# A change to a kernel

A Trainium2 kernel in raw Bass. Each change is traced through the code before it is run; then its result is given, and at the end why.

## The inputs

From the reference program:

~~~python
D_MODEL = 1024
BATCH = 1
SEQ = 1024
DEPTH = 2
GRID_W = 64
CTX_LEN = 256
ROPE_BASE = 10000.0
A_HEADS = 4
A_DQK = D_MODEL // (8 * A_HEADS)
A_DV = 2 * A_DQK
A_WIDTH = A_HEADS * A_DV
A_QK = A_HEADS * 2 * A_DQK
Q_BLOCK = 128
B_HEADS = 4
B_DK = D_MODEL // (4 * B_HEADS)
B_DV = D_MODEL // (4 * B_HEADS)
B_WIDTH = B_HEADS * B_DV
B_QK = B_HEADS * B_DK
RET_CHUNK = 128
RET_LOG_GAMMA = tuple(math.log(1.0 - 2.0 ** (-5 - h)) for h in range(B_HEADS))
C_GROUPS = 4
C_WIDTH = D_MODEL // 4
C_GW = C_WIDTH // C_GROUPS
POOL_WINDOWS = (2, 4, 8, 16)
D_WIDTH = D_MODEL // 4
CONV_K = 31
MIX_WIDTH = A_WIDTH + B_WIDTH + C_WIDTH + D_WIDTH
D_FF = ((8 * D_MODEL + 3 * 256 - 1) // (3 * 256)) * 256
COL_SIZES = (A_QK, A_WIDTH, B_QK, B_WIDTH, A_QK, B_QK, B_WIDTH, B_WIDTH, C_WIDTH, 2 * D_WIDTH)
CTX_COLS = A_QK + A_WIDTH + B_QK + B_WIDTH
IN_COLS = sum(COL_SIZES)
kernel_name = 'hybrid_diffusion_parallel_groups'
_drawn_inputs = setup_inputs
def setup_inputs(seed: int = 0) -> dict:
    key = jax.random.key(seed)
    ks = jax.random.split(key, 28)
    L, D = DEPTH, D_MODEL
    def nrm(k, shape, s):
        return jax.random.normal(k, shape, jnp.float32) * s
    def gain(k, shape):
        return 1.0 + 0.1 * jax.random.normal(k, shape, jnp.float32)
    return {
        'x': nrm(ks[0], (BATCH, SEQ, D), 1.0),
        'c': nrm(ks[1], (BATCH, D), 1.0),
        'ctx': nrm(ks[2], (BATCH, CTX_LEN, D), 1.0),
        'c_ctx': nrm(ks[3], (D,), 1.0),
        'w_ada': nrm(ks[4], (L, D, 6 * D), 0.5 * D ** -0.5),
        'b_ada': nrm(ks[5], (L, 6 * D), 0.02),
        'g_pre_mix': gain(ks[6], (L, D)),
        'g_post_mix': gain(ks[7], (L, D)),
        'g_pre_ffn': gain(ks[8], (L, D)),
        'g_post_ffn': gain(ks[9], (L, D)),
        'w_in': nrm(ks[10], (L, D, IN_COLS), D ** -0.5),
        'w_out': nrm(ks[11], (L, MIX_WIDTH, D), MIX_WIDTH ** -0.5),
        'lam_q1': nrm(ks[12], (L, A_DQK), 0.1),
        'lam_k1': nrm(ks[13], (L, A_DQK), 0.1),
        'lam_q2': nrm(ks[14], (L, A_DQK), 0.1),
        'lam_k2': nrm(ks[15], (L, A_DQK), 0.1),
        'g_subln': gain(ks[16], (L, A_DV)),
        'w_pool': nrm(ks[17], (L, C_GROUPS, C_GW, C_GW), C_GW ** -0.5),
        's_pool': 0.5 + 0.1 * jax.random.normal(ks[18], (L, C_WIDTH), jnp.float32),
        'conv_w': nrm(ks[19], (L, CONV_K, 1, D_WIDTH), CONV_K ** -0.5),
        'conv_b': nrm(ks[20], (L, D_WIDTH), 0.02),
        'conv_ln_g': gain(ks[21], (L, D_WIDTH)),
        'conv_ln_b': nrm(ks[22], (L, D_WIDTH), 0.02),
        'w_conv_out': nrm(ks[23], (L, D_WIDTH, D_WIDTH), D_WIDTH ** -0.5),
        'w_ffn_gate': nrm(ks[24], (L, D, D_FF), D ** -0.5),
        'w_ffn_up': nrm(ks[25], (L, D, D_FF), D ** -0.5),
        'w_ffn_down': nrm(ks[26], (L, D_FF, D), D_FF ** -0.5),
    }
def setup_inputs(seed=0):
    import zlib
    import numpy as np
    out = dict(_drawn_inputs(seed))
    spreads = {}
    factors = {'lam_q1': 26.857,
     'lam_k1': 5.361,
     'lam_q2': 8.0,
     'lam_k2': 200.0,
     'conv_b': 8.0,
     'conv_ln_g': 2.724,
     'conv_ln_b': 35.899,
     'g_subln': 3.816,
     's_pool': 3.522}
    for name, (base, spread) in spreads.items():
        noise = np.random.default_rng([zlib.crc32(name.encode()), seed]).standard_normal(out[name].shape)
        drawn = base * np.exp(spread * noise) if base else spread * noise
        out[name] = jnp.asarray(drawn.astype(out[name].dtype))
    for name, factor in factors.items():
        out[name] = (out[name] * factor).astype(out[name].dtype)
    return out
~~~

## The kernel

This version passes the check below. Parts that the changes do not touch are left out, as marked.

~~~python
import math
from contextlib import ExitStack
import numpy as np
import concourse.bass as bass
from concourse import mybir
ALU = mybir.AluOpType
ACT = mybir.ActivationFunctionType
AX = mybir.AxisListType
F32 = mybir.dt.float32
F16 = mybir.dt.float16
P = 128
D = 1024
KD = D // P
LAYERS = 2
CTX, LAT = 256, 1024
TOK = CTX + LAT
NTILE = TOK // P
# ... lines 18 to 23 left out
HB, DK = 4, 64
TAPS, HALF = 31, 15
PADW = HALF + CTX + HALF + LAT + HALF
SEG = ((HALF, 0, CTX), (2 * HALF + CTX, CTX, LAT))
WS, XS = 64.0, 16.0
UNS = 1.0 / (WS * XS)
H, U, G, Y = 0, 8, 16, 24
# ... lines 31 to 45 left out
class Chain:
    def __init__(self, eng, s):
        self.eng, self.s, self.base, self.k = eng, s, 0, 0
    def link(self, ins):
        ins.then_inc(self.s, 1)
        self.k += 1
        self.eng.wait_ge(self.s, self.base + self.k)
# ... lines 53 to 58 left out
def build(nc, a, out):
    with ExitStack() as ctx:
        def sb(name, shape, dt=F32):
            return ctx.enter_context(nc.sbuf_tensor(name, shape, dt))
        def sem(name):
            return ctx.enter_context(nc.semaphore(name))
        R = sb("R", [P, 32, TOK])
        X = sb("X", [P, 4 * PADW])
        stage = sb("stage", [P, 2, KD, P])
        whi = sb("whi", [P, 2, KD, P], F16)
        wlo = sb("wlo", [P, 2, KD, P], F16)
# ... lines 70 to 76 stand in the diff
        vec = sb("vec", [P, LAYERS, 3, 2, 2, KD])
        csil = sb("csil", [P, KD, 2])
        bada = sb("bada", [P, 48])
        tiny = sb("tiny", [P, 44])
        lamv = tiny[:, 8:24]
        rtab = tiny[:, 26:44]
        nhalf = tiny[:, 0:1]
# ... lines 84 to 88 left out
        st8 = sb("st8", [P, 4, 8])
        rl, rinv = st8[:, 3, 0:4], st8[:, 3, 4:8]
        PS = ctx.enter_context(nc.psum_tensor("PS", [P, 8, 512], F32))
# ... lines 92 to 95 left out
        def hlr(row, n, part, c0, w):
            return R16[:, row:row + n, bass.ds(part * TOK + c0, w)]
# ... lines 98 to 104 left out
        def xrow(i):
            return X[:, i * PADW:i * PADW + TOK]
        Xpad = X[:, :].rearrange("p (r t) -> p r t", r=4)
        Gpad = R[:, G:G + 7, :].rearrange("p r t -> p (r t)")[:, 0:6 * PADW].rearrange("p (r t) -> p r t", r=6)
        vtok = X[:, 0:NTILE * 256].rearrange("p (t c) -> p t c", c=256)
        Vst = X[:, 0:NTILE * 256].bitcast(F16).rearrange("p (t h x e) -> p t h x e", t=NTILE, h=HA, x=2)
        Sb = X[:, 2 * PADW:2 * PADW + NTILE * 256].rearrange("p (t c) -> p t c", c=256)
        wpw = SW[:, 0:512].rearrange("p (k e) -> p k e", k=2)
        wpool = SW[:, 512:768].rearrange("p (k e) -> p k e", k=2)
        stk = SW[:, :].bitcast(F16)[:, 0:4 * 352].rearrange("p (j c) -> p j c", j=4)
        Kst = R16[:, G:G + 4, :].rearrange("p r t -> p (r t)").rearrange("p (h t) -> p h t", h=8)
        Qst = R16[:, G + 4:G + 8, :].rearrange("p r t -> p (r t)").rearrange("p (h t) -> p h t", h=8)
# ... lines 117 to 123 stand in the diff
        wtb = [R16[:, row, c0:c0 + 2 * w].rearrange("p (x c) -> p x c", x=2)
               for row, c0, w in ((U + 6, 0, 512), (U + 6, 1024, 512), (U + 6, 2048, 256), (U + 7, 1536, 512))]
        AO = R[:, U + 7, 0:768].rearrange("p (i h e) -> p i h e", i=3, h=HA)
        cross = rtab[:, 0:8]
        wend = rtab[:, 8:16]
        g128 = rtab[:, 16:18]
        PER_LAYER = dict(
# ... lines 131 to 138 stand in the diff
            vt_ps=NTILE, vt_hi=NTILE, vt_done=NTILE, g_tanh=NF, ffn_hi=NF, ffn_lo=NF)
        S = {n: sem(n) for n in
             ("consts smalls b_ada csil c_tanh lam_dots lam_exp ada_used vec_ready small_const w_hi w_lo units "
# ... lines 142 to 162 left out
        def at(name, l):
            return PER_LAYER[name] * l
# ... lines 165 to 182 left out
        UK = gemm_list()
        assert len(UK) == LAYERS * LAYER_UNITS
        def row_lat(l, after_mix=True):
# ... lines 186 to 191 stand in the diff
            return SEG[1:] if first_tok(l) else SEG
        def streams(t0):
            return [(0, CTX, TOK)] if t0 else [(1, 0, CTX), (0, CTX, TOK)]
        def attend_runs(l):
            runs = [("l", CT, NTILE - CT, NTILE)]
# ... lines 197 to 227 left out
        def _(sp):
            sp.dma_start(small[:, :, :], a["small"]).then_inc(S["smalls"], 16)
            sp.dma_start(csil[:, :, :], a["c2"]).then_inc(S["smalls"], 16)
            sp.dma_start(T[:, 0:256], a["lam"]).then_inc(S["smalls"], 16)
            sp.dma_start(bada[:, 0:ADA_FIRST], a["b_ada"][:, 0:ADA_FIRST]).then_inc(S["b_ada"], 16)
            sp.dma_start(ones[:, :], a["ones"]).then_inc(S["smalls"], 16)
            for d in range(KD):
                sp.dma_start(R[:, H + d, :], a["x"][d]).then_inc(S["h_in"], 16)
# ... lines 236 to 242 stand in the diff
                sp.dma_start(ffn_ring[j].rearrange("p (k m) -> p k m", k=KD),
                             a["w_ada"][bass.ds(i + ADA_F0, 1)].rearrange("a p k m -> p (a k) m")
                             ).then_inc(ffn_ring_landed[j], 16)
# ... lines 246 to 260 left out
            for l in range(LAYERS):
# ... lines 262 to 267 left out
                for j in range(2):
                    sp.dma_start(R[:, Y + j, :], a["cnt"][j]).then_inc(S["cd_tab"], 16)
                sp.dma_start(SW[:, :], a["swb"][l]).then_inc(S["cd_tab"], 16)
# ... lines 271 to 318 left out
        def _(pe):
            mm = nc.tensor.matmul
# ... lines 321 to 442 left out
            for i in range(ADA_FIRST):
                pe.wait_ge(ada_landed[i % 8], 32)
                for k in range(KD):
# ... lines 446 to 452 stand in the diff
                u0 = unit0(l, "in")
                pe.wait_ge(S["u_done"], 2 * KD * l + KD)
                pe.wait_ge(S["root"], 4 * l + 1)
# ... lines 456 to 492 left out
                for i, row in enumerate((G, G + 1, G + 4, G + 5)):
                    tr = 0 if i < 2 else t0
                    if i >= 2:
                        pe.wait_ge(S["roped"], at("roped", l) + i - 1)
                    for c0, c1 in spans(tr):
                        last = mm(slot(i % 2, tr)[:, c0 - tr:c1 - tr], perm[:, :], R[:, row, c0:c1],
                                  start=True, stop=True)
                    last.then_inc(S["roped_ps"], 1)
                def tok_turn(i):
                    t = B_ORDER[i]
# ... lines 503 to 585 stand in the diff
                    gemm_unit(u0 + 16 + u, u % 2, KD, U, 0 if u < 2 or u >= 4 else t0)
                    for m, (i, c0, c1) in enumerate(rotary(l)):
                        if i == u - 1:
# ... lines 589 to 638 left out
        def _(act):
            A = nc.scalar.activation
# ... lines 641 to 666 left out
            def modulate(l, norm, t0):
                for d in range(KD):
                    act.wait_ge(S["u_scaled"], KD * (2 * l + norm) + d + 1)
                    row = xrow(2 + d % 2)
                    for st, c0, c1 in streams(t0):
                        last = A(row[:, c0:c1], row[:, c0:c1], ACT.Identity,
                                 scale=vv(l, 0, norm, st, d), bias=vv(l, 1, norm, st, d))
# ... lines 674 to 729 left out
            for l in range(LAYERS):
# ... lines 731 to 735 left out
                def cd_evac(i, j, r):
                    kind, dst = ((ACT.Copy, Gpad[:, 2 + j, :]), (ACT.Tanh, Gpad[:, j, :]), (ACT.Copy, Xpad[:, j, :]))[r]
                    for p0, c0, n in segs(l):
                        last = A(dst[:, p0:p0 + n], slot(j, t0)[:, c0 - t0:c0 - t0 + n], kind,
                                 scale=UNS if r == 0 else UNS * 0.5)
# ... lines 741 to 749 left out
                units(u0 + 6, 4, lambda i, j, r: A(R[:, bass.ds(G + i, 1), :], slot(j), ACT.Copy,
                                                   scale=UNS).then_inc(S["slot_free"], 1))
                units(u0 + 10, 2, lambda i, j, r: A(R[:, G + 4 + i, t0:], slot(j, t0), ACT.Copy,
                                                    scale=UNS).then_inc(S["slot_free"], 1))
                units(u0 + 12, 4, lambda i, j, r: A(R[:, bass.ds(G + 6 + i, 1), t0:], slot(j, t0), ACT.Tanh,
                                                    scale=UNS * 0.5).then_inc(S["gate_tanh"], 1))
                for j in range(2):
                    for c, (c0, c1) in enumerate(sp0):
                        n = j * len(sp0) + c
                        act.wait_ge(S["pool_ps"], at("pool_ps", l) + n + 1)
                        A(hl(Y + 4 + j, 0, c0, c1), PS[:, 6 + n % 2, 0:c1 - c0], ACT.Copy,
                          scale=sm(l, "s_pool", j)).then_inc(S["pool_hi"], 1)
                for j in range(2):
                    act.wait_ge(S["centered"], at("centered", l) + j + 1)
                    A(xrow(j)[:, t0:], R[:, Y + 6 + j, t0:], ACT.Square).then_inc(S["cd_sq"], 1)
                act.wait_ge(S["var_ps"], at("var_ps", l) + 1)
                A(xrow(2)[:, t0:], slot(1, t0), ACT.Sqrt, scale=1.0 / 256, bias=epsv[:, 1:2]).then_inc(S["ln_root"], 1)
                for j in range(2):
                    act.wait_ge(S["zed"], at("zed", l) + j + 1)
                    A(xrow(j)[:, t0:], R[:, Y + 6 + j, t0:], ACT.Tanh, scale=0.5).then_inc(S["zed_tanh"], 1)
                for e in range(2):
                    for c, (c0, c1) in enumerate(sp0):
                        n = e * len(sp0) + c
# ... lines 773 to 799 stand in the diff
                    act.wait_ge(S["units"], u + 1)
                    if v < 4:
                        tr = 0 if v < 2 else t0
                        A(arow(v)[:, tr:TOK], slot(v % 2, tr), ACT.Copy, scale=UNS * XS).then_inc(S["slot_free"], 1)
                    elif v == 5:
                        for j in range(2):
                            A(arow(4 + j), slot(j), ACT.Copy, scale=UNS * XS).then_inc(S["slot_free"], 1)
                    for m, (i, c0, c1) in enumerate(rotary(l)):
                        if i == v - 1:
                            act.wait_ge(S["rot"], at("rot", l) + m + 1)
                            A(arow16(i, 2 * c0, c0 + c1), T[:, 512:512 + c1 - c0], ACT.Copy).then_inc(S["rot_hi"], 1)
                for n, (m, i, j, c0, c1) in enumerate(stacks(l)):
                    if n % 2 == 0:
                        act.wait_ge(S["stk_ps"], at("stk_ps", l) + n + 1)
                        A((Kst, Qst)[i // 2][:, 4 * (i % 2) + j, c0:c1], PS[:, STACK_BANKS[n % 4], 0:c1 - c0],
                          ACT.Copy).then_inc(S["stk_act"], 1)
                for t in range(NTILE):
                    act.wait_ge(S["vt_ps"], at("vt_ps", l) + t + 1)
                    A(Vst[:, t, :, 0, :], PS[:, VALUE_BANKS[t % 4], 0:256].rearrange("p (h e) -> p h e", h=HA),
                      ACT.Copy).then_inc(S["vt_hi"], 1)
                for run, t_first, nt, nk in attend_runs(l):
                    attend(l, run, t_first, nt, nk)
                def out_evac(i, j, r):
                    act.wait_ge(S["sq_used"], i + (KD * (4 * l + 1) - 1))
                    A(xrow(2 + j)[:, t0:], slot(j, t0), ACT.Square, scale=UNS).then_inc(S["sq_ready"], 1)
                    A(R[:, bass.ds(U + i, 1), t0:], slot(j, t0), ACT.Copy, scale=UNS).then_inc(S["slot_free"], 1)
# ... lines 826 to 856 left out
        def _(dve):
            TS, TT, STT = nc.vector.tensor_scalar, nc.vector.tensor_tensor, nc.vector.scalar_tensor_tensor
            RED = nc.vector.tensor_reduce
# ... lines 860 to 1027 left out
            for l in range(LAYERS):
# ... lines 1029 to 1055 left out
                def b_step(first_tap, gate, row0):
                    def f(i, j, r):
                        for x in range(3):
                            tap(3 * i + (first_tap + x))
                        if gate:
                            dve.wait_ge(S["gate_tanh"], at("gate_tanh", l) + i + 1)
                            row = R[:, bass.ds(G + 6 + i, 1), t0:]
# ... lines 1063 to 1081 left out
                for j in range(2):
                    acc = R[:, Y + 6 + j, t0:]
                    own.link(TT(acc, acc, xrow(2)[:, t0:], ALU.mult))
                    TS(acc, acc, sm(l, "ln_g", j), sm(l, "ln_b", j), ALU.mult, ALU.add).then_inc(S["zed"], 1)
                for j in range(2):
                    dve.wait_ge(S["zed_tanh"], at("zed_tanh", l) + j + 1)
                    STT(xrow(j)[:, t0:], xrow(j)[:, t0:], 1.0, R[:, Y + 6 + j, t0:],
                        ALU.add, ALU.mult).then_inc(S["silu"], 1)
                for e in range(2):
                    for c, (c0, c1) in enumerate(sp0):
                        n = e * len(sp0) + c
                        dve.wait_ge(S["pw_hi"], at("pw_hi", l) + n + 1)
                        STT(hl(Y + 6 + e, 1, c0, c1), PS[:, 6 + n % 2, 0:c1 - c0], XS * 0.5,
                            hl(Y + 6 + e, 0, c0, c1), ALU.mult, ALU.subtract).then_inc(S["pw_done"], 1)
                dve.wait_ge(S["b_tab"], at("b_tab", l) + 32)
                for i, row in enumerate((G, G + 1, G + 4, G + 5)):
# ... lines 1098 to 1100 left out
                    for x, (c0, c1) in enumerate(ch):
# ... lines 1102 to 1104 left out
                        if x == len(ch) - 1:
                            last.then_inc(S["roped"], 1)
                        else:
                            own.link(last)
                    dve.wait_ge(S["roped"], at("roped", l) + i + 1)
# ... lines 1110 to 1192 stand in the diff
                    for m, (i, c0, c1) in enumerate(rotary(l)):
                        if i != v - 1:
                            continue
                        w, row = c1 - c0, arow(i)
# ... lines 1197 to 1201 left out
                        TT(T[:, 512:512 + w], row[:, c0:c1], T[:, 0:w], ALU.add).then_inc(S["rot"], 1)
                        dve.wait_ge(S["rot_hi"], at("rot_hi", l) + m + 1)
                        TT(arow16(i, c0 + c1, 2 * c1), T[:, 512:512 + w], arow16(i, 2 * c0, c0 + c1),
                           ALU.subtract).then_inc(S["rot_lo"], 1)
                for n, (m, i, j, c0, c1) in enumerate(stacks(l)):
                    if n % 2:
                        dve.wait_ge(S["stk_ps"], at("stk_ps", l) + n + 1)
                        nc.vector.tensor_copy((Kst, Qst)[i // 2][:, 4 * (i % 2) + j, c0:c1],
                                              PS[:, STACK_BANKS[n % 4], 0:c1 - c0]).then_inc(S["stk_dve"], 1)
                for t in range(NTILE):
                    dve.wait_ge(S["vt_hi"], at("vt_hi", l) + t + 1)
                    TT(Vst[:, t, :, 1, :], PS[:, VALUE_BANKS[t % 4], 0:256].rearrange("p (h e) -> p h e", h=HA),
                       Vst[:, t, :, 0, :], ALU.subtract).then_inc(S["vt_done"], 1)
# ... lines 1215 to 1224 left out
                for q, nf in enumerate(FPARTS):
# ... lines 1226 to 1236 left out
                    def down_evac(i, j, r):
                        if q:
                            dve.wait_ge(S["units"], i + (unit0(l, "down", q) + 1))
                            row = R[:, bass.ds(Y + i, 1), t0:]
# ... lines 1241 to 1253 left out
        def _(pool):
            TT = nc.gpsimd.tensor_tensor
# ... lines 1256 to 1272 left out
            for l in range(LAYERS):
# ... lines 1274 to 1286 left out
                for j in range(2):
# ... lines 1288 to 1295 left out
                    for half, w in ((0, a_), (64, b_)):
                        for p0, c0, n in segs(l):
                            last = TT(R[half:half + 64, Y + 2 + j, c0:c0 + n], w[half:half + 64, p0:p0 + n],
                                      R[half:half + 64, Y + j, c0:c0 + n], ALU.mult)
                    own.link(last)
                    for p0, c0, n in segs(l):
# ... lines 1302 to 1310 stand in the diff
                        TT(st8[:, 2, 0:4], st8[:, 1, 0:4], nhalf[:, 0:1].to_broadcast([P, 4]),
                           ALU.pow).then_inc(S[f"o_pow_{run}{l}"], 1)
                for inst in range(4 * l + 1, 4 * l + (5 if l < LAYERS - 1 else 4)):
                    add_squares(inst, t0)
def _tables():
    f = np.float32
    tok = np.arange(LAT)
    row, col = (tok // 64).astype(f), (tok % 64).astype(f)
# ... lines 1319 to 1340 left out
    dmask = np.zeros((P, 2, HB, P))
    rtab = np.zeros((P, 18))
    for h in range(HB):
# ... lines 1344 to 1350 left out
        rtab[64 * (h % 2):64 * (h % 2) + 64, 16 + h // 2] = gam[h] ** P
    cnt = np.zeros((2, P, TOK))
    for g, w in enumerate((2, 4, 8, 16)):
        for n, c0 in ((CTX, 0), (LAT, CTX)):
# ... lines 1355 to 1362 stand in the diff
    L, k, n = w.shape
    u = w.reshape(L, k // P, P, n // P, P).transpose(0, 3, 2, 1, 4)
    return np.ascontiguousarray(u if order is None else u[:, order])
# ... lines 1366 to 1409 left out
~~~

## The check

Each version is built for the chip and then run in the instruction-level simulator with its race detector on. The run must end, and the outputs must be finite and agree with the reference within bounds. A version can fail by a data race, a semaphore race, a deadlock, NaN or inf, wrong values, a read of memory that it has not written, or a refusal by the build. The simulator fills memory that was never written with NaN and refuses most reads of bytes that still belong to an earlier tile.

## Change 1, to the kernel above

~~~diff
--- before.py
+++ after.py
@@ -70,7 +70,6 @@
         ident = sb("ident", [P, P])
         ones = sb("ones", [P, P])
         perm = sb("perm", [P, P])
-        blockm = sb("blockm", [P, P])
         SW = sb("SW", [P, 768])
         T = sb("T", [P, 1024])
         small = sb("small", [P, LAYERS, SM_W])
@@ -117,7 +116,11 @@
         RB = R[:, 18:20, :].rearrange("p r t -> p (r t)")
         dmask = RB[:, 0:1024].rearrange("p (d h c) -> p d h c", d=2, h=HB)
         pmask = RB[:, 1024:2048].rearrange("p (d h c) -> p d h c", d=2, h=HB)
-        ysum = RB[:, 2048:2560]
+        ycross = RB[:, 2048:2560]
+        ysum = [T[:, 0:512], T[:, 512:1024]]
+        Sf = R[:, Y:Y + 2, :].rearrange("p r t -> p (r t)").rearrange("p (t c) -> p t c", c=256)
+        vw_fwd = SW[:, 0:512]
+        KV_BANKS = ((7, 4), (5, 2))
         P1 = [R[:, U + i, :] for i in range(2)]
         P2 = [R[:, U + 2 + i, :] for i in range(2)]
         Wt = [R[:, U + 4 + i, :] for i in range(2)]
@@ -131,8 +134,8 @@
             cd_tab=64, pads_zero=1, glu=2, conv=TAPS * 4, pooled=2, pool_ps=6, pool_hi=6, pool_done=6,
             mean_ps=1, centered=2, cd_sq=2, var_ps=1, ln_root=1, zed=2, zed_tanh=2, silu=2, pw_ps=6, pw_hi=6, pw_done=6,
             b_tab=32, gate_tanh=4, roped_ps=4, roped=4, d_tab=16,
-            tr_ps=NTILE, v_tok=NTILE, k_tok=NTILE, vw=NTILE - 1, kv_ps=NTILE - 1, state=NTILE,
-            tr2_ps=NTILE - 1, k_tok2=NTILE - 1, vw2=NTILE - 1, kv2_ps=NTILE - 1, state2=NTILE,
+            states_zero=2, tr_ps=NTILE, v_tok=NTILE, k_tok=NTILE, vw=NTILE, kv_ps=NTILE, state=NTILE - 1, kv_fwd=NTILE - 1,
+            state_fwd=NTILE - 1,
             sc_ps=NTILE, masked=NTILE, y_ps=NTILE, y_mid=NTILE, y_sq=NTILE, y_var=NTILE, y_pow=NTILE, y_norm=NTILE,
             yt_ps=NTILE, yb_sum=NTILE, yb_hi=NTILE, yb_done=NTILE,
             a_tab=64, perm_ps=12, rot=12, rot_hi=12, rot_lo=12, stk_ps=48, stk_act=24, stk_dve=24,
@@ -186,6 +189,8 @@
             return CTX if l == LAYERS - 1 else 0
         block = ctx.enter_context(nc.Block())
         B_ORDER = [1, 0] + list(range(NTILE - 1, CT - 1, -1))
+        def fwd_products(i):
+            return sum(t < NTILE - 1 for t in B_ORDER[:i + 1])
         def first_tok(l):
             return CTX if l == LAYERS - 1 else 0
         def segs(l):
@@ -236,7 +241,7 @@
             for i in range(ADA_FIRST):
                 sp.dma_start(R[:, G + i, 0:1024].rearrange("p (k m) -> p k m", k=KD), a["w_ada"][i]
                              ).then_inc(ada_landed[i % 8], 16)
-            for name, dst in (("ident", ident), ("blockm", blockm), ("rtab", rtab)):
+            for name, dst in (("ident", ident), ("rtab", rtab)):
                 sp.dma_start(dst[:, :], a[name]).then_inc(S["consts"], 16)
             def modulation(i, j):
                 sp.wait_ge(S["ada_used"], i + (ADA_F0 - 1))
@@ -446,7 +451,7 @@
                     last = mm(PSF[:, 3072 + 2 * i:3074 + 2 * i], R[:, G + i, k * P:(k + 1) * P],
                               csil[:, k, :], start=(k == 0), stop=(k == KD - 1))
                 last.then_inc(S["ada_used"], 1)
-            pe.wait_ge(S["consts"], 48)
+            pe.wait_ge(S["consts"], 32)
             for l in range(LAYERS):
                 t0 = first_tok(l)
                 sp0 = spans(t0)
@@ -503,83 +508,75 @@
                     if i == 0:
                         pe.wait_ge(S["roped"], at("roped", l) + 4)
                         pe.wait_ge(S["pw_done"], at("pw_done", l) + 2 * len(sp0))
-                    else:
-                        pe.wait_ge(S["k_tok"], at("k_tok", l) + i)
+                    elif i >= 2:
+                        pe.wait_ge(S["k_tok"], at("k_tok", l) + i - 1)
                     for q, row in enumerate((G + 2, G + 3, G, G + 1)):
-                        last = nc.tensor.transpose(PS[:, 6, q * P:(q + 1) * P], R[:, row, t * P:(t + 1) * P], ident[:, :])
+                        last = nc.tensor.transpose(PS[:, (6, 3)[i % 2], q * P:(q + 1) * P], R[:, row, t * P:(t + 1) * P],
+                                                   ident[:, :])
                     last.then_inc(S["tr_ps"], 1)
-                def backward_kv(i):
+                def products(i):
                     pe.wait_ge(S["vw"], at("vw", l) + i + 1)
                     pe.wait_ge(S["k_tok"], at("k_tok", l) + i + 1)
-                    pe.wait_ge(S["state"], at("state", l) + i + 1)
-                    for q in range(2):
-                        last = mm(PS[:, 7, q * P:(q + 1) * P], T[:, (i % 2) * 256 + q * P:(i % 2) * 256 + (q + 1) * P],
-                                  T[:, 512 + (i % 2) * 256 + q * P:512 + (i % 2) * 256 + (q + 1) * P],
-                                  start=True, stop=True)
+                    if i >= 2:
+                        pe.wait_ge(S["state"], at("state", l) + i - 1)
+                        pe.wait_ge(S["kv_fwd"], at("kv_fwd", l) + fwd_products(i - 2))
+                    for dr, vw in enumerate((T[:, 512:1024], vw_fwd)):
+                        for q in range(2):
+                            if (i < NTILE - 1, B_ORDER[i] < NTILE - 1)[dr]:
+                                last = mm(PS[:, KV_BANKS[dr][i % 2], q * P:(q + 1) * P],
+                                          T[:, (i % 2) * 256 + q * P:(i % 2) * 256 + (q + 1) * P],
+                                          vw[:, (i % 2) * 256 + q * P:(i % 2) * 256 + (q + 1) * P], start=True, stop=True)
                     last.then_inc(S["kv_ps"], 1)
                 tok_turn(0)
                 for i in range(NTILE):
                     if i + 1 < NTILE:
                         tok_turn(i + 1)
-                        backward_kv(i)
+                    products(i)
                 tq = t0 // P
-                def keys_and_scores(t):
-                    if t == 0:
-                        pe.wait_ge(S["k_tok"], at("k_tok", l) + NTILE)
-                        pe.wait_ge(S["roped"], at("roped", l) + 4)
+                def inner_scores(t):
+                    if t == tq:
+                        pe.wait_ge(S["state"], at("state", l) + NTILE - 1)
+                        pe.wait_ge(S["kv_fwd"], at("kv_fwd", l) + NTILE - 1)
                     else:
-                        pe.wait_ge(S["k_tok2"], at("k_tok2", l) + t)
-                    if t < NTILE - 1:
-                        for q in range(2):
-                            last = nc.tensor.transpose(PS[:, 6, q * P:(q + 1) * P], R[:, G + q, t * P:(t + 1) * P],
-                                                       ident[:, :])
-                        last.then_inc(S["tr2_ps"], 1)
-                    if t >= tq:
-                        if t > tq:
-                            pe.wait_ge(S["masked"], at("masked", l) + t - tq)
-                        for h in range(HB):
-                            b, q = 64 * (h % 2), h // 2
-                            last = mm(PS[:, 4 * (h % 2), q * P:(q + 1) * P], R[b:b + 64, G + q, t * P:(t + 1) * P],
-                                      R[b:b + 64, G + 4 + q, t * P:(t + 1) * P], start=True, stop=True)
-                        last.then_inc(S["sc_ps"], 1)
+                        pe.wait_ge(S["masked"], at("masked", l) + t - tq)
+                    for h in range(HB):
+                        b, q = 64 * (h % 2), h // 2
+                        last = mm(PS[:, 4 * (h % 2), q * P:(q + 1) * P], R[b:b + 64, G + q, t * P:(t + 1) * P],
+                                  R[b:b + 64, G + 4 + q, t * P:(t + 1) * P], start=True, stop=True)
+                    last.then_inc(S["sc_ps"], 1)
                 def retained_out(t):
                     n = t - tq
                     if n:
                         pe.wait_ge(S["y_mid"], at("y_mid", l) + n)
+                    if t == 0:
+                        pe.wait_ge(S["states_zero"], at("states_zero", l) + 2)
+                    else:
+                        pe.wait_ge(S["state_fwd"], at("state_fwd", l) + t)
+                    for dr in range(2):
+                        for q in range(2):
+                            mm(PS[:, 2, dr * 256 + q * P:dr * 256 + (q + 1) * P], R[:, G + 4 + q, t * P:(t + 1) * P],
+                               (Sf, Sb)[dr][:, t, q * P:(q + 1) * P], start=True, stop=True)
                     pe.wait_ge(S["masked"], at("masked", l) + n + 1)
                     for dr in range(2):
                         for h in range(HB):
-                            mm(PS[:, 1, dr * 256 + h * 64:dr * 256 + (h + 1) * 64], pmask[:, dr, h, :],
-                               vtok[:, t, h * 64:(h + 1) * 64], start=True, stop=True)
-                    pe.wait_ge(S["state2"], at("state2", l) + t + 1)
-                    for dr in range(2):
-                        for q in range(2):
-                            st = T[:, 512 + (t % 2) * 256 + q * P:512 + (t % 2) * 256 + (q + 1) * P] if dr == 0 \
-                                else Sb[:, t, q * P:(q + 1) * P]
-                            last = mm(PS[:, 2, dr * 256 + q * P:dr * 256 + (q + 1) * P],
-                                      R[:, G + 4 + q, t * P:(t + 1) * P], st, start=True, stop=True)
+                            last = mm(PS[:, 1, dr * 256 + h * 64:dr * 256 + (h + 1) * 64], pmask[:, dr, h, :],
+                                      vtok[:, t, h * 64:(h + 1) * 64], start=True, stop=True)
                     last.then_inc(S["y_ps"], 1)
-                keys_and_scores(0)
-                for t in range(NTILE):
+                def turned_out(n):
+                    pe.wait_ge(S["y_norm"], at("y_norm", l) + n + 1)
+                    if n:
+                        pe.wait_ge(S["yb_sum"], at("yb_sum", l) + n)
+                    for q in range(4):
+                        last = nc.tensor.transpose(PS[:, 3, q * P:(q + 1) * P], ysum[n % 2][:, q * P:(q + 1) * P], ident[:, :])
+                    last.then_inc(S["yt_ps"], 1)
+                inner_scores(tq)
+                for t in range(tq, NTILE):
+                    retained_out(t)
                     if t < NTILE - 1:
-                        pe.wait_ge(S["vw2"], at("vw2", l) + t + 1)
-                        pe.wait_ge(S["k_tok2"], at("k_tok2", l) + t + 1)
-                        pe.wait_ge(S["state2"], at("state2", l) + t + 1)
-                        for q in range(2):
-                            last = mm(PS[:, 7, q * P:(q + 1) * P], T[:, q * P:(q + 1) * P],
-                                      T[:, 256 + q * P:256 + (q + 1) * P], start=True, stop=True)
-                        last.then_inc(S["kv2_ps"], 1)
-                    if t >= tq:
-                        retained_out(t)
-                    if t < NTILE - 1:
-                        keys_and_scores(t + 1)
-                    if t >= tq:
-                        pe.wait_ge(S["y_norm"], at("y_norm", l) + t - tq + 1)
-                        if t > tq:
-                            pe.wait_ge(S["yb_sum"], at("yb_sum", l) + t - tq)
-                        for q in range(4):
-                            last = nc.tensor.transpose(PS[:, 3, q * P:(q + 1) * P], ysum[:, q * P:(q + 1) * P], ident[:, :])
-                        last.then_inc(S["yt_ps"], 1)
+                        inner_scores(t + 1)
+                    if t > tq:
+                        turned_out(t - tq - 1)
+                turned_out(NTILE - tq - 1)
                 pe.wait_ge(S["a_tab"], at("a_tab", l) + 64)
                 pe.wait_ge(S["yb_sum"], at("yb_sum", l) + NTILE - tq)
                 for u in range(A_UNITS):
@@ -773,27 +770,41 @@
                         act.wait_ge(S["pw_ps"], at("pw_ps", l) + n + 1)
                         A(hl(Y + 6 + e, 0, c0, c1), PS[:, 6 + n % 2, 0:c1 - c0], ACT.Copy,
                           scale=XS * 0.5).then_inc(S["pw_hi"], 1)
+                def forward_product(i):
+                    t = B_ORDER[i]
+                    act.wait_ge(S["kv_ps"], at("kv_ps", l) + i + 1)
+                    if t < NTILE - 1:
+                        for b in (0, 64):
+                            last = A(Sf[b:b + 64, t + 1, :].rearrange("p (q e) -> p q e", q=2)[:, :, b:b + 64],
+                                     PS[b:b + 64, KV_BANKS[1][i % 2], 0:256].rearrange("p (q e) -> p q e", q=2)[:, :, b:b + 64],
+                                     ACT.Copy)
+                        last.then_inc(S["kv_fwd"], 1)
+                act.wait_ge(S["states_zero"], at("states_zero", l) + 1)
                 for i in range(NTILE):
                     act.wait_ge(S["tr_ps"], at("tr_ps", l) + i + 1)
-                    A(vtok[:, B_ORDER[i], :], PS[:, 6, 0:256], ACT.Copy).then_inc(S["v_tok"], 1)
+                    A(vtok[:, B_ORDER[i], :], PS[:, (6, 3)[i % 2], 0:256], ACT.Copy).then_inc(S["v_tok"], 1)
                     if i >= 2:
                         act.wait_ge(S["kv_ps"], at("kv_ps", l) + i - 1)
-                    A(T[:, (i % 2) * 256:(i % 2) * 256 + 256], PS[:, 6, 256:512], ACT.Copy).then_inc(S["k_tok"], 1)
+                    A(T[:, (i % 2) * 256:(i % 2) * 256 + 256], PS[:, (6, 3)[i % 2], 256:512], ACT.Copy).then_inc(S["k_tok"], 1)
+                    if i:
+                        forward_product(i - 1)
+                forward_product(NTILE - 1)
                 tq = t0 // P
-                act.wait_ge(S["kv_ps"], at("kv_ps", l) + NTILE - 1)
-                for t in range(NTILE):
-                    if t < NTILE - 1:
-                        act.wait_ge(S["tr2_ps"], at("tr2_ps", l) + t + 1)
-                        if t:
-                            act.wait_ge(S["kv2_ps"], at("kv2_ps", l) + t)
-                        A(T[:, 0:256], PS[:, 6, 0:256], ACT.Copy).then_inc(S["k_tok2"], 1)
-                    if t >= tq:
-                        n = t - tq
-                        act.wait_ge(S["y_mid"], at("y_mid", l) + n + 1)
-                        A(SW[:, 0:512], ysum, ACT.Square).then_inc(S["y_sq"], 1)
-                        act.wait_ge(S["yb_sum"], at("yb_sum", l) + n + 1)
-                        A(hlr(Y + 2, 2, 0, t * P, P), SW[:, 0:256].rearrange("p (j t) -> p j t", j=2), ACT.Copy,
-                          scale=XS * 0.5 * UNS).then_inc(S["yb_hi"], 1)
+                act.wait_ge(S["kv_ps"], at("kv_ps", l) + NTILE)
+                def gated_hi(n):
+                    t = n + tq
+                    act.wait_ge(S["yb_sum"], at("yb_sum", l) + n + 1)
+                    A(hlr(Y + 2, 2, 0, t * P, P), R[:, G + 6:G + 8, t * P:(t + 1) * P], ACT.Copy,
+                      scale=XS * 0.5 * UNS).then_inc(S["yb_hi"], 1)
+                for n in range(NTILE - tq):
+                    if n >= 2:
+                        gated_hi(n - 2)
+                    act.wait_ge(S["y_mid"], at("y_mid", l) + n + 1)
+                    if n:
+                        act.wait_ge(S["y_var"], at("y_var", l) + n)
+                    A(SW[:, 0:512], ysum[n % 2], ACT.Square).then_inc(S["y_sq"], 1)
+                for n in (NTILE - tq - 2, NTILE - tq - 1):
+                    gated_hi(n)
                 for v in range(A_UNITS):
                     u = u0 + 16 + v
                     hi_part(u + 1, 1 - v % 2, KD)
@@ -1110,83 +1121,98 @@
                 def by_head(col0, half):
                     return rtab[:, col0 + 4 * half:col0 + 4 * half + 4].rearrange("p (h e) -> p h e", e=1).to_broadcast([P, HB, 64])
                 heads = lambda ap: ap.rearrange("p (h e) -> p h e", h=HB)
-                dve.memset(Sb[:, B_ORDER[0], :], 0.0).then_inc(S["state"], 1)
-                for i in range(NTILE - 1):
-                    t, nx = B_ORDER[i], B_ORDER[i + 1]
+                def weighted(i):
+                    t = B_ORDER[i]
                     dve.wait_ge(S["v_tok"], at("v_tok", l) + i + 1)
                     if i >= 2:
                         dve.wait_ge(S["kv_ps"], at("kv_ps", l) + i - 1)
-                    TT(heads(T[:, 512 + (i % 2) * 256:768 + (i % 2) * 256]), heads(vtok[:, t, :]), by_head(8, 1),
-                       ALU.mult).then_inc(S["vw"], 1)
+                    c = (i % 2) * 256
+                    TT(heads(T[:, 512 + c:768 + c]), heads(vtok[:, t, :]), by_head(8, 1), ALU.mult)
+                    TT(heads(vw_fwd[:, c:c + 256]), heads(vtok[:, t, :]), by_head(8, 0), ALU.mult).then_inc(S["vw"], 1)
+                weighted(0)
+                for i in range(NTILE - 1):
+                    weighted(i + 1)
+                    t, nx = B_ORDER[i], B_ORDER[i + 1]
                     dve.wait_ge(S["kv_ps"], at("kv_ps", l) + i + 1)
-                    dve.wait_ge(S["state"], at("state", l) + i + 1)
-                    own.link(TT(Sb[:, nx, :].rearrange("p (q e) -> p q e", q=2),
-                                PS[:, 7, 0:256].rearrange("p (q e) -> p q e", q=2),
-                                blockm[:, :].rearrange("p (q e) -> p q e", q=1).to_broadcast([P, 2, P]), ALU.mult))
+                    if i:
+                        dve.wait_ge(S["state"], at("state", l) + i)
+                    else:
+                        dve.wait_ge(S["states_zero"], at("states_zero", l) + 2)
                     for q in range(2):
-                        last = STT(Sb[:, nx, q * P:(q + 1) * P], Sb[:, t, q * P:(q + 1) * P], g128[:, q:q + 1],
-                                   Sb[:, nx, q * P:(q + 1) * P], ALU.mult, ALU.add)
+                        for b in (0, 64):
+                            c = q * P + b
+                            last = STT(Sb[b:b + 64, nx, c:c + 64], Sb[b:b + 64, t, c:c + 64], g128[b:b + 64, q:q + 1],
+                                       PS[b:b + 64, KV_BANKS[0][i % 2], c:c + 64], ALU.mult, ALU.add)
                     last.then_inc(S["state"], 1)
                 tq = t0 // P
-                Sf = lambda t: T[:, 512 + (t % 2) * 256:768 + (t % 2) * 256]
-                dve.memset(Sf(0), 0.0).then_inc(S["state2"], 1)
-                dve.wait_ge(S["d_tab"], at("d_tab", l) + 16)
-                dve.wait_ge(S["k_tok"], at("k_tok", l) + NTILE)
-                for t in range(NTILE):
-                    if t < NTILE - 1:
-                        if t:
-                            dve.wait_ge(S["kv2_ps"], at("kv2_ps", l) + t)
-                        TT(heads(T[:, 256:512]), heads(vtok[:, t, :]), by_head(8, 0), ALU.mult).then_inc(S["vw2"], 1)
-                    n = t - tq
-                    if n >= 0:
-                        dve.wait_ge(S["sc_ps"], at("sc_ps", l) + n + 1)
-                        if n:
-                            dve.wait_ge(S["y_ps"], at("y_ps", l) + n)
-                        for dr in range(2):
-                            for x in range(2):
-                                last = TT(pmask[:, dr, x:HB:2, :], PS[:, 4 * x, 0:256].rearrange("p (h c) -> p h c", h=2),
-                                          dmask[:, dr, x:HB:2, :], ALU.mult)
-                        last.then_inc(S["masked"], 1)
-                    if t < NTILE - 1:
-                        dve.wait_ge(S["kv2_ps"], at("kv2_ps", l) + t + 1)
-                        dve.wait_ge(S["state2"], at("state2", l) + t + 1)
-                        if n > 0:
-                            dve.wait_ge(S["y_ps"], at("y_ps", l) + n)
-                        own.link(TT(Sf(t + 1).rearrange("p (q e) -> p q e", q=2),
-                                    PS[:, 7, 0:256].rearrange("p (q e) -> p q e", q=2),
-                                    blockm[:, :].rearrange("p (q e) -> p q e", q=1).to_broadcast([P, 2, P]), ALU.mult))
-                        for q in range(2):
-                            last = STT(Sf(t + 1)[:, q * P:(q + 1) * P], Sf(t)[:, q * P:(q + 1) * P], g128[:, q:q + 1],
-                                       Sf(t + 1)[:, q * P:(q + 1) * P], ALU.mult, ALU.add)
-                        last.then_inc(S["state2"], 1)
-                    if n < 0:
-                        continue
-                    y8 = ysum.rearrange("p (g e) -> p g e", g=8)
-                    s8 = SW[:, 0:512].rearrange("p (g e) -> p g e", g=8)
-                    b8 = lambda ap: ap.rearrange("p (g e) -> p g e", e=1).to_broadcast([P, 8, 64])
+                NQ = NTILE - tq
+                y8 = lambda n: ysum[n % 2].rearrange("p (g e) -> p g e", g=8)
+                s8 = SW[:, 0:512].rearrange("p (g e) -> p g e", g=8)
+                c8 = ycross.rearrange("p (g e) -> p g e", g=8)
+                b8 = lambda ap: ap.rearrange("p (g e) -> p g e", e=1).to_broadcast([P, 8, 64])
+                def forward_state(t):
+                    if t > 1:
+                        dve.wait_ge(S["state_fwd"], at("state_fwd", l) + t - 1)
+                    for q in range(2):
+                        last = STT(Sf[:, t, q * P:(q + 1) * P], Sf[:, t - 1, q * P:(q + 1) * P], g128[:, q:q + 1],
+                                   Sf[:, t, q * P:(q + 1) * P], ALU.mult, ALU.add)
+                    last.then_inc(S["state_fwd"], 1)
+                def masks(n):
+                    dve.wait_ge(S["sc_ps"], at("sc_ps", l) + n + 1)
+                    if n:
+                        dve.wait_ge(S["y_ps"], at("y_ps", l) + n)
+                    for x in range(2):
+                        last = TT(pmask[:, :, x:HB:2, :],
+                                  PS[:, 4 * x, 0:256].rearrange("p (d h c) -> p d h c", d=1, h=2).to_broadcast([P, 2, 2, P]),
+                                  dmask[:, :, x:HB:2, :], ALU.mult)
+                    last.then_inc(S["masked"], 1)
+                def centre(n):
                     dve.wait_ge(S["y_ps"], at("y_ps", l) + n + 1)
-                    if n:
-                        dve.wait_ge(S["yb_done"], at("yb_done", l) + n)
-                    own.link(TT(s8, PS[:, 2, :].rearrange("p (g e) -> p g e", g=8), b8(cross), ALU.mult))
-                    own.link(TT(ysum, PS[:, 1, :], SW[:, 0:512], ALU.add))
-                    own.link(RED(st8[:, 0, :], y8, AX.X, ALU.add))
+                    own.link(TT(c8, PS[:, 2, :].rearrange("p (g e) -> p g e", g=8), b8(cross), ALU.mult))
+                    if n >= 2:
+                        dve.wait_ge(S["yt_ps"], at("yt_ps", l) + n - 1)
+                    own.link(TT(ysum[n % 2], PS[:, 1, :], ycross, ALU.add))
+                    own.link(RED(st8[:, 0, :], y8(n), AX.X, ALU.add))
                     own.link(TS(st8[:, 1, :], st8[:, 0, :], 1.0 / 64, None, ALU.mult))
-                    TT(y8, y8, b8(st8[:, 1, :]), ALU.subtract).then_inc(S["y_mid"], 1)
+                    TT(y8(n), y8(n), b8(st8[:, 1, :]), ALU.subtract).then_inc(S["y_mid"], 1)
+                def variance(n):
                     dve.wait_ge(S["y_sq"], at("y_sq", l) + n + 1)
                     own.link(RED(st8[:, 2, :], s8, AX.X, ALU.add))
                     TS(st8[:, 3, :], st8[:, 2, :], 1.0 / 64, 1e-6, ALU.mult, ALU.add).then_inc(S["y_var"], 1)
+                def normalise(n):
                     dve.wait_ge(S["y_pow"], at("y_pow", l) + n + 1)
-                    TT(y8, y8, b8(st8[:, 0, :]), ALU.mult).then_inc(S["y_norm"], 1)
+                    TT(y8(n), y8(n), b8(st8[:, 2, :]), ALU.mult).then_inc(S["y_norm"], 1)
+                def gated(n):
+                    tok = slice((n + tq) * P, (n + tq + 1) * P)
                     dve.wait_ge(S["yt_ps"], at("yt_ps", l) + n + 1)
-                    for dr in range(2):
-                        last = TT(SW[:, dr * 256:(dr + 1) * 256].rearrange("p (j t) -> p j t", j=2),
-                                  PS[:, 3, dr * 256:(dr + 1) * 256].rearrange("p (j t) -> p j t", j=2),
-                                  R[:, G + 6 + 2 * dr:G + 8 + 2 * dr, t * P:(t + 1) * P], ALU.mult)
-                    own.link(last)
-                    TT(SW[:, 0:256], SW[:, 0:256], SW[:, 256:512], ALU.add).then_inc(S["yb_sum"], 1)
+                    gates = R[:, G + 6:G + 10, tok]
+                    own.link(TT(gates, PS[:, 3, :].rearrange("p (j t) -> p j t", j=4), gates, ALU.mult))
+                    TT(gates[:, 0:2, :], gates[:, 0:2, :], gates[:, 2:4, :], ALU.add).then_inc(S["yb_sum"], 1)
+                def gated_lo(n):
+                    t = n + tq
                     dve.wait_ge(S["yb_hi"], at("yb_hi", l) + n + 1)
-                    STT(hlr(Y + 2, 2, 1, t * P, P), SW[:, 0:256].rearrange("p (j t) -> p j t", j=2), XS * 0.5 * UNS,
+                    STT(hlr(Y + 2, 2, 1, t * P, P), R[:, G + 6:G + 8, t * P:(t + 1) * P], XS * 0.5 * UNS,
                         hlr(Y + 2, 2, 0, t * P, P), ALU.mult, ALU.subtract).then_inc(S["yb_done"], 1)
+                dve.wait_ge(S["kv_fwd"], at("kv_fwd", l) + NTILE - 1)
+                dve.wait_ge(S["kv_ps"], at("kv_ps", l) + NTILE)
+                for t in range(1, tq + 1):
+                    forward_state(t)
+                dve.wait_ge(S["d_tab"], at("d_tab", l) + 16)
+                for n in range(NQ + 2):
+                    if n < NQ:
+                        masks(n)
+                    if n >= 2:
+                        gated(n - 2)
+                    if 1 <= n <= NQ:
+                        variance(n - 1)
+                    if n + tq + 1 < NTILE:
+                        forward_state(n + tq + 1)
+                    if n >= 2:
+                        gated_lo(n - 2)
+                    if n < NQ:
+                        centre(n)
+                    if 1 <= n <= NQ:
+                        normalise(n - 1)
                 dve.wait_ge(S["a_tab"], at("a_tab", l) + 64)
                 for v in range(A_UNITS):
                     lo_part(u0 + 16 + v + 1, (v + 1) % 2, KD)
@@ -1302,9 +1328,12 @@
                         last = TT(R[:, Y + 2 + j, c0:c0 + n], R[:, Y + 2 + j, c0:c0 + n], src[:, p0:p0 + n], ALU.subtract)
                     last.then_inc(S["pooled"], 1)
                     pool.wait_ge(S["pooled"], at("pooled", l) + j + 1)
+                pool.memset(Sf[:, :, :], 0.0).then_inc(S["states_zero"], 1)
+                pool.wait_ge(S["roped"], at("roped", l) + 4)
+                pool.memset(Sb[:, :, :], 0.0).then_inc(S["states_zero"], 1)
                 for n in range(NTILE - t0 // P):
                     pool.wait_ge(S["y_var"], at("y_var", l) + n + 1)
-                    TT(st8[:, 0, :], st8[:, 3, :], nhalf[:, 0:1].to_broadcast([P, 8]), ALU.pow).then_inc(S["y_pow"], 1)
+                    TT(st8[:, 2, :], st8[:, 3, :], nhalf[:, 0:1].to_broadcast([P, 8]), ALU.pow).then_inc(S["y_pow"], 1)
                 for run, t_first, nt, nk in attend_runs(l):
                     with pool.Fori(0, nt) as r:
                         pool.wait_ge(S[f"o_var_{run}{l}"], r + 1)
@@ -1355,8 +1384,7 @@
             pos = np.arange(n)
             k = np.clip(pos + w - w // 2, 0, n) - np.clip(pos - w // 2, 0, n)
             cnt[g // 2, 64 * (g % 2):64 * (g % 2) + 64, c0:c0 + n] = 1.0 / k
-    blockm = np.kron(np.eye(2), np.ones((64, 64)))
-    return {"ident": np.eye(P, dtype=f), "ones": np.ones((P, P), f), "blockm": blockm.astype(f), "rtab": rtab.astype(f),
+    return {"ident": np.eye(P, dtype=f), "ones": np.ones((P, P), f), "rtab": rtab.astype(f),
             "ropeA": ropeA, "ropeB": ropeB, "permA": permA, "permB": permB, "stk": stk.reshape(P, -1).view(f),
             "dmask": dmask.astype(f).reshape(P, -1), "cnt": cnt.astype(f)}
 def _units(w, order=None):
~~~

### Trace

1. Hunks in order.
- `blockm` is dropped, with its DMA and table entry; `consts` wait goes from 48 to 32.
- New or redefined names: `ycross` = RB 2048:2560, `ysum` = two halves of T, `Sf` = `R[:, Y:Y + 2, :]` viewed as 10 x 256, `vw_fwd` = SW 0:512, `KV_BANKS` = ((7,4),(5,2)).
- PER_LAYER: `states_zero`=2, `vw` and `kv_ps` 10, `state` 9, `kv_fwd` 9, `state_fwd` 9; `tr2_ps`, `k_tok2`, `vw2`, `kv2_ps`, `state2` go.
- `fwd_products(i)` counts tiles below 9 in `B_ORDER`.
- PE: transposes alternate banks 6 and 3; `products` does both directions; then `inner_scores`, `retained_out`, `turned_out`.
- ACT: `forward_product` copies diagonal blocks of banks 5/2 into Sf; `gated_hi` reads rows G+6, G+7.
- DVE: `weighted`, diagonal-only STT into Sb, `forward_state`, and a pipelined norm; `gated` writes in place into `R[:, G + 6:G + 10, tok]`.
- Pool: memsets of Sf and Sb; the power goes to `st8[:, 2, :]`.

2. `consts`: the loop now has two names, 2 x 16 = 32, and PE waits for 32. The printed lines use `blockm` nowhere after the change. This agrees.

3. Are the counts right? `B_ORDER` is [1,0,9,8,7,6,5,4,3,2]. `fwd_products` gives 1,2,2,3,...,9. `kv_fwd` rises once per tile with `t < NTILE - 1`, so 9. `state` rises for i = 0..8, so 9. `state_fwd` rises for t = 1..9, so 9: tq singles and then `n + tq + 1 < NTILE`. `vw` and `kv_ps` rise for i = 0..9. The constants match the loops.

4. `products` by hand.
- i=0: banks 7 and 5, after `vw` 1 and `k_tok` 1.
- i=2 (t=9): waits `state` 1 and `kv_fwd` 1; writes bank 7 only, since `B_ORDER[2]` is 9.
- i=5: waits `state` 4 and `kv_fwd` 3; the STT of i=3 read bank 4 and the copy of i=3 read bank 2, and both are covered.
- i=9: direction 0 is skipped and bank 2 is written after `kv_fwd` `fwd_products(7)` = 7, which covers i=7.

Bank reuse is closed. The T slots are guarded by `kv_ps` i-1 on both ACT and DVE.

5. Bank 3 at `tok_turn(1)`: there is no wait for i=1. Turn 0 waited `roped` 4 and `pw_done`, and PE is in order. For i >= 2, `k_tok` i-1 covers the ACT reads of turn i-2. Closed as far as printed; the definition of `slot` is left out.

6. Sb: X from 2650 to 5210, over xrow(2) and xrow(3). Pool waits `roped` 4, which DVE raises after its last read of xrow(2). DVE waits `states_zero` 2 before the first STT, so the zeros in the off-diagonal blocks are there. Diagonal STT operands at b = 0 and 64 all start on the same partition. One operand is in PSUM, which the Trainium skill's page "PSUM — Partial Sum Buffer" permits for a VectorE instruction. Closed.

7. Sf: which rows are these, and who else holds them? `H, U, G, Y = 0, 8, 16, 24`, so `Sf` is rows 24 and 25, all 128 partitions, all 2 x 1280 columns (10 x 256 = 2560).
- `cnt`: `sp.dma_start(R[:, Y + j, :], a["cnt"][j])` puts the table into rows 24 and 25, and Pool reads it in the `ALU.mult` lines. Pool's memset follows `pool.wait_ge(S["pooled"], at("pooled", l) + j + 1)`, so it is after those reads. That use is closed.
- Gates: `units(u0 + 12, 4, lambda i, j, r: A(R[:, bass.ds(G + 6 + i, 1), t0:], slot(j, t0), ACT.Tanh` writes rows 22, 23, 24 and 25 for i = 0..3. For i = 2 and 3 the rows are G+8 = 24 = Y and G+9 = 25 = Y+1. DVE in `b_step` takes the same rows: `row = R[:, bass.ds(G + 6 + i, 1), t0:]`. The removed code read them as late as the gating, `R[:, G + 6 + 2 * dr:G + 8 + 2 * dr, ...]`, where dr=1 is rows 24 and 25. The new code reads them as well, in `gates = R[:, G + 6:G + 10, tok]`.

So the backward gates live in the very bytes of Sf for the whole of this stretch.

8. Is there an order between the memset and the gates? The first Pool line is `pool.memset(Sf[:, :, :], 0.0).then_inc(S["states_zero"], 1)`, and the wait for `roped` comes only after it. The last wait before it is on Pool's own `pooled`, which says nothing about ACT's Tanh or DVE's gate work.

In the other direction, ACT's `act.wait_ge(S["states_zero"], ... + 1)` stands after all units and the pointwise work, so it does not hold back the Tanh. The gate write must already come after the cnt reads (otherwise the table would be lost), but that orders it against `pooled`, not against the later memset. The overview page of the Trainium skill says that engines run in parallel and synchronise only through semaphores. Pool's memset and ACT's Tanh thus both write rows 24 and 25 with nothing between them, and so does DVE's work on those rows. This is a data race in layer 0.

The `pooled` wait might be thought to put Pool behind the gates; it cannot, as gates written before `pooled` would have replaced cnt under Pool's reads.

9. What values would follow? With the memset last, the backward gates are zero. With it first, the gates fill Sf, and slot 0 and the off-diagonal blocks are nonzero. In either case `forward_product` copies diagonal blocks over gate columns, and `gated` at tile n writes rows 24 and 25 at `tok`: tile 0 writes row 24 columns 0..127, inside Sf slot 0, and the later tiles write into other slots. For instance tile 5 touches row 24 columns 640..767, in slot 2. The final product is wrong on every schedule. NaN is not implied, as all bytes are written and finite.

10. Remaining places.
- `ysum` halves: `centre(n)` waits `yt_ps` n-1 before reusing half n%2, which covers `turned_out(n-2)`. T's former readers end at `kv_ps` 10, which DVE waits for.
- SW under Square: ACT waits `kv_ps` 10 and then `y_var` n. Closed.
- `st8[:, 2, :]`: Pool writes it after `y_var`; `normalise(n)` reads it after `y_pow`, and before the next `variance` DVE waits in `gated(n)` for `yt_ps` n+1, which PE raises only after `y_norm` n+1.
- The loads into SW and T for the A stage are in left-out lines, so nothing is claimed of them.
- `masked`: `masks(n)` waits `y_ps` n before rewriting pmask. Closed.

11. Weighing. Two faults share one cause, the overlap of Sf with gate rows G+8 and G+9. The unordered pair of writes by Pool and ACT in layer 0 is met first and is a matter of missing order, so a race detector would be expected to report it before any output is compared. Wrong values stand behind it on every schedule. The forecast is a data race, with wrong values as the second possibility.

Verdict before the run: it fails with a data race (chance of passing: 4 in 100).

### Result

The version failed with a data race.

~~~text
RaceCondition: Single-core race (core 0)
WRITE(R) without proper synchronization with prior op WRITE(R) which is Pool instruction #42, but this WRITE is only synchronized with Pool instructions through #41.
Prior Instruction I-16756 :  PL Memset wait:S[pooled]>=2 out=[dt.float32@R_set+30720:[[40960, 128], [1, 2560]]] mode=Const constant=0  update:S[states_zero]++1
Current Instruction I-10912 : ACT Activation wait:S[units]>=15 out=[dt.float32@R_set+30720:[[40960, 128], [1, 1280]]] in=[dt.float32@PS_set:[[4096, 128], [1, 1280]], 0, 0.00048828125, 0] func=ActivationFunctionType.Tanh  update:S[gate_tanh]++1
~~~

## Trying a fix

Steps 7 and 8 found this fault. Offset 30720 is 24 * 1280, row `Y`, which is `G + 8`; the later WRITE, ACT's `Tanh` at `units` 15, knows Pool only through #41, while the `Sf` memset, #42, waits only for `pooled` 2.

~~~diff
--- before.py
+++ after.py
@@ -108,5 +108,5 @@
         vtok = X[:, 0:NTILE * 256].rearrange("p (t c) -> p t c", c=256)
         Vst = X[:, 0:NTILE * 256].bitcast(F16).rearrange("p (t h x e) -> p t h x e", t=NTILE, h=HA, x=2)
-        Sb = X[:, 2 * PADW:2 * PADW + NTILE * 256].rearrange("p (t c) -> p t c", c=256)
+        Sb = X[:, 2 * PADW:2 * PADW + NTILE * 128].rearrange("p (t c) -> p t c", c=128)
         wpw = SW[:, 0:512].rearrange("p (k e) -> p k e", k=2)
         wpool = SW[:, 512:768].rearrange("p (k e) -> p k e", k=2)
@@ -119,5 +119,5 @@
         ycross = RB[:, 2048:2560]
         ysum = [T[:, 0:512], T[:, 512:1024]]
-        Sf = R[:, Y:Y + 2, :].rearrange("p r t -> p (r t)").rearrange("p (t c) -> p t c", c=256)
+        Sf = X[:, 2 * PADW + NTILE * 128:2 * PADW + NTILE * 256].rearrange("p (t c) -> p t c", c=128)
         vw_fwd = SW[:, 0:512]
         KV_BANKS = ((7, 4), (5, 2))
@@ -554,7 +554,9 @@
                         pe.wait_ge(S["state_fwd"], at("state_fwd", l) + t)
                     for dr in range(2):
-                        for q in range(2):
-                            mm(PS[:, 2, dr * 256 + q * P:dr * 256 + (q + 1) * P], R[:, G + 4 + q, t * P:(t + 1) * P],
-                               (Sf, Sb)[dr][:, t, q * P:(q + 1) * P], start=True, stop=True)
+                        for h in range(HB):
+                            b, q = 64 * (h % 2), h // 2
+                            mm(PS[:, (2, 7)[h % 2], dr * 128 + q * 64:dr * 128 + (q + 1) * 64],
+                               R[b:b + 64, G + 4 + q, t * P:(t + 1) * P],
+                               (Sf, Sb)[dr][b:b + 64, t, q * 64:(q + 1) * 64], start=True, stop=True)
                     pe.wait_ge(S["masked"], at("masked", l) + n + 1)
                     for dr in range(2):
@@ -776,9 +778,9 @@
                     if t < NTILE - 1:
                         for b in (0, 64):
-                            last = A(Sf[b:b + 64, t + 1, :].rearrange("p (q e) -> p q e", q=2)[:, :, b:b + 64],
+                            last = A(Sf[b:b + 64, t + 1, :].rearrange("p (q e) -> p q e", q=2),
                                      PS[b:b + 64, KV_BANKS[1][i % 2], 0:256].rearrange("p (q e) -> p q e", q=2)[:, :, b:b + 64],
                                      ACT.Copy)
                         last.then_inc(S["kv_fwd"], 1)
-                act.wait_ge(S["states_zero"], at("states_zero", l) + 1)
+                act.wait_ge(S["states_zero"], at("states_zero", l) + 2)
                 for i in range(NTILE):
                     act.wait_ge(S["tr_ps"], at("tr_ps", l) + i + 1)
@@ -1142,5 +1144,6 @@
                         for b in (0, 64):
                             c = q * P + b
-                            last = STT(Sb[b:b + 64, nx, c:c + 64], Sb[b:b + 64, t, c:c + 64], g128[b:b + 64, q:q + 1],
+                            last = STT(Sb[b:b + 64, nx, q * 64:(q + 1) * 64], Sb[b:b + 64, t, q * 64:(q + 1) * 64],
+                                       g128[b:b + 64, q:q + 1],
                                        PS[b:b + 64, KV_BANKS[0][i % 2], c:c + 64], ALU.mult, ALU.add)
                     last.then_inc(S["state"], 1)
@@ -1155,6 +1158,6 @@
                         dve.wait_ge(S["state_fwd"], at("state_fwd", l) + t - 1)
                     for q in range(2):
-                        last = STT(Sf[:, t, q * P:(q + 1) * P], Sf[:, t - 1, q * P:(q + 1) * P], g128[:, q:q + 1],
-                                   Sf[:, t, q * P:(q + 1) * P], ALU.mult, ALU.add)
+                        last = STT(Sf[:, t, q * 64:(q + 1) * 64], Sf[:, t - 1, q * 64:(q + 1) * 64], g128[:, q:q + 1],
+                                   Sf[:, t, q * 64:(q + 1) * 64], ALU.mult, ALU.add)
                     last.then_inc(S["state_fwd"], 1)
                 def masks(n):
@@ -1169,5 +1172,8 @@
                 def centre(n):
                     dve.wait_ge(S["y_ps"], at("y_ps", l) + n + 1)
-                    own.link(TT(c8, PS[:, 2, :].rearrange("p (g e) -> p g e", g=8), b8(cross), ALU.mult))
+                    for x in range(2):
+                        last = TT(c8[:, x:8:2, :], PS[:, (2, 7)[x], 0:256].rearrange("p (g e) -> p g e", g=4),
+                                  cross[:, x:8:2].rearrange("p (g e) -> p g e", e=1).to_broadcast([P, 4, 64]), ALU.mult)
+                    own.link(last)
                     if n >= 2:
                         dve.wait_ge(S["yt_ps"], at("yt_ps", l) + n - 1)
@@ -1329,7 +1335,7 @@
                     last.then_inc(S["pooled"], 1)
                     pool.wait_ge(S["pooled"], at("pooled", l) + j + 1)
-                pool.memset(Sf[:, :, :], 0.0).then_inc(S["states_zero"], 1)
                 pool.wait_ge(S["roped"], at("roped", l) + 4)
-                pool.memset(Sb[:, :, :], 0.0).then_inc(S["states_zero"], 1)
+                pool.memset(Sf[:, 0, :], 0.0).then_inc(S["states_zero"], 1)
+                pool.memset(Sb[:, B_ORDER[0], :], 0.0).then_inc(S["states_zero"], 1)
                 for n in range(NTILE - t0 // P):
                     pool.wait_ge(S["y_var"], at("y_var", l) + n + 1)
~~~

The gates keep rows 24 and 25. Diagonal blocks alone take 10 * 128 words per direction, so both states fit the 2560 words of `Sb`, after `roped` 4. Matmuls over 64 partitions need no zeros; odd heads go to bank 7, free after `state` 9 and guarded by `y_mid`. Risks are the strided views of `c8` and `cross`, and a second fault in left-out users of X or T. A pass is more likely than not. Chance of passing: 74 in 100.

The patched version passed the check.

The run confirms that the race on rows 24 and 25 is gone and that the packed states give right values; the patched version was not run on a chip. The patch cures the fault. It gives up the `Sf` memset ahead of `roped`, and each tile takes eight cross matmuls in place of four. "need no zeros" holds for the off-diagonal blocks only: the starting states, slot 0 of `Sf` and slot 1 of `Sb`, are still zeroed.

## Why change 1 failed

Two engines that write the same bytes need a semaphore between the writes; the rule comes from the message and the code, with the overview page's statement that engines synchronise only through semaphores. In the earlier passing kernel the printed lines put nothing but gates into those rows between the last read of `cnt` and the gating.

A chip would be harmed too (not run): whichever write lands last, `forward_product` and `gated` still share those bytes.

The trace in hindsight. The forecast was right. Steps 7 and 8 decided it. One step is false in part. Step 9 says "the later tiles write into other slots", but tile 1 writes row 24 columns 128..255, still inside slot 0 (columns 0..255); in that row the tiles from 2 on are the ones that leave it. The counts in steps 3 and 4 recount correctly. Step 9's second fault, wrong values, is not shown by the run, which reports only the race; the patched version does not have it, because `Sf` no longer overlaps gate rows. Step 5 rested on the left-out definition of `slot`, and step 10 left the A-stage loads open.

To carry over. When a change places a new buffer in rows of a shared tensor, compute its row numbers and look up every other name and offset that reaches them (`Y` and `G + 8` are both 24 here), then check that its lifetime does not overlap theirs, and find the order, by semaphores where the engines differ, between its conflicting accesses, the memset included, and each of theirs. An order for the memset alone would not have been enough here, since the gates must outlive the states' writes.
